# A change to a kernel

A Trainium2 kernel in raw Bass. Each change is traced through the code before it is run; then its result is given, and at the end why.

## The inputs

From the reference program:

~~~python
D_MODEL = 1024
BATCH = 1
SEQ = 512
DEPTH = 2
DEC_BATCH = 8
DEC_SEQ = 1
PAST_LEN = 512
PAGE_SIZE = 128
N_MIXERS = 2
N_HEADS = 16
HEAD_DIM = D_MODEL // N_HEADS
D_FF = 2816
CONV_WIDTH = 31
D_PLE = 256
Q_BLOCK = 128
RMS_EPS = 1e-6
LN_EPS = 1e-5
LOGIT_BIAS_INIT = -7.0
N_ATTN_LAYERS = (DEPTH + 1) // 2
N_CONV_LAYERS = DEPTH // 2
kernel_name = "stickbreaking_conformer_macaron_step"
~~~

The reference program's inputs, by name, type and shape:

~~~text
x_prompt: float32 [1, 512, 1024]
x_sample: float32 [8, 1, 1024]
cache_k: float32 [1, 40, 128, 16, 64]
cache_v: float32 [1, 40, 128, 16, 64]
state_conv: float32 [1, 8, 30, 1024]
page_table: int32 [8, 4]
p_prompt: float32 [2, 1, 512, 256]
p_sample: float32 [2, 8, 1, 256]
norm_ffn1: float32 [2, 1024]
ffn1_wg: float32 [2, 1024, 2816]
ffn1_wu: float32 [2, 1024, 2816]
ffn1_wd: float32 [2, 2816, 1024]
norm_mix: float32 [2, 1024]
attn_w_qkv: float32 [1, 1024, 3072]
attn_q_norm: float32 [1, 64]
attn_k_norm: float32 [1, 64]
attn_logit_bias: float32 [1, 16]
attn_w_o: float32 [1, 1024, 1024]
conv_w_in: float32 [1, 1024, 2048]
conv_w_dw: float32 [1, 31, 1024]
conv_b_dw: float32 [1, 1024]
conv_ln_g: float32 [1, 1024]
conv_ln_b: float32 [1, 1024]
conv_w_out: float32 [1, 1024, 1024]
norm_ffn2: float32 [2, 1024]
ffn2_wg: float32 [2, 1024, 2816]
ffn2_wu: float32 [2, 1024, 2816]
ffn2_wd: float32 [2, 2816, 1024]
norm_ple: float32 [2, 1024]
ple_w_gate: float32 [2, 1024, 1024]
ple_w_proj: float32 [2, 256, 1024]
~~~

## The kernel

This version passes the check below. Parts that the changes do not touch are left out, as marked.

~~~python
from collections import namedtuple
from contextlib import ExitStack
import concourse.bass as bass
from concourse import mybir
F32 = mybir.dt.float32
F32R = mybir.dt.float32r
BF16 = mybir.dt.bfloat16
I32 = mybir.dt.int32
ACT = mybir.ActivationFunctionType
ALU = mybir.AluOpType
AX = mybir.AxisListType
ds = bass.ds
P = 128
D = 1024
KD = D // P
# ... lines 16 to 21 left out
T = TP + NS
HALF = T // 2
# ... lines 24 to 39 left out
BLK = KD // 2 * P
# ... lines 41 to 52 left out
def build(nc, io):
    ctx = ExitStack()
    with ctx:
        def sb(name, shape, dt=F32):
            return ctx.enter_context(nc.sbuf_tensor(name, shape, dt))
        def sem(name):
            return ctx.enter_context(nc.semaphore(name))
        x = sb("x", [P, KD, T])
        w_raw = sb("w_raw", [P, 2, SLAB])
        w_hi = sb("w_hi", [P, 2, KD * P], F32R)
        w_lo = sb("w_lo", [P, 2, KD * P], F32R)
# ... lines 64 to 86 left out
        def phase_memory(start, *specs):
            with ExitStack() as stack:
                if start:
                    stack.enter_context(nc.sbuf_tensor(f"before_{specs[0][0]}", [P, start // 4], F32))
                return [stack.enter_context(nc.sbuf_tensor(n, s, d)) for n, s, d in specs]
# ... lines 92 to 96 left out
        s_act2, wx_hi, s_sum = phase_memory(
            R1, ("s_act2", [P, 2, T], F32), ("wx_hi", [P, 3, BLK], F32R), ("s_sum", [P, 4, BLK], F32))
        wx_lo, wd_hi, wd_lo = phase_memory(
            2 * T * 4 + 7 * BLK * 4, ("wx_lo", [P, 3, BLK], F32R), ("wd_hi", [P, KD * P], F32R), ("wd_lo", [P, KD * P], F32R))
        a_hi, a_lo = phase_memory(RA, ("a_hi", [P, FP, T], F32R), ("a_lo", [P, FP, T], F32R))
        h7_hi, h7_lo, w_raw1, tap4, ident4, diag_made = phase_memory(
            RH, ("h7_hi", [P, 4, 7, HALF], F32R), ("h7_lo", [P, 4, 7, HALF], F32R), ("w_raw1", [P, 8 * HALF], F32),
# ... lines 104 to 112 left out
        y, mean_4, diag4, st_rows, st = phase_memory(
            RH, ("y", [P, KD, T], F32), ("mean_4", [P, T], F32), ("diag4", [P, KD, 4, GROUPS, Q], F32),
            ("st_rows", [4 * PAD, 2, D], F32), ("st", [P, KD, NS, PAD], F32))
# ... lines 116 to 120 left out
        ps = ctx.enter_context(nc.psum_tensor("ps", [P, 4, 2, 512], F32))
# ... lines 122 to 137 left out
        def halves(ap):
            return ap.rearrange("p (b n) -> p b n", b=2)
        def slot(s):
            return ps[:, s, :, 0:HALF]
# ... lines 142 to 146 left out
        slab_used = sem("slab_used")
        evac = sem("evac")
        raw_in = [[sem(f"raw_in{c}{n}") for n in range(2)] for c in range(2)]
        s_sum_ok = sem("s_sum_ok")
        part_hi = sem("part_hi")
        part_lo = sem("part_lo")
        part_mm = sem("part_mm")
        kept_ok = sem("kept_ok")
        block_ok = sem("block_ok")
# ... lines 156 to 162 left out
        h_sum_ok = sem("h_sum_ok")
        h7_hi_ok = sem("h7_hi_ok")
        h7_lo_ok = sem("h7_lo_ok")
# ... lines 166 to 201 left out
        for layer in range(2):
            for name in (("load",) if layer == 0 else ()) + ("up1", "down1", "mix", "mixout", "up2", "down2", "ple"):
# ... lines 204 to 207 left out
                if name[:2] == "up":
# ... lines 209 to 238 left out
        def split_hi(act, n, half, j, cols=KD * P):
            act.wait_ge(slab_in[j], 16 * half + 16)
            if not isinstance(n, int) or n:
                act.wait_ge(slab_used, n - 1)
            act.activation(w_hi[:, j, 0:cols], w_raw[:, j, 0:cols], ACT.Copy).then_inc(slab_hi, 1)
        def split_lo(dve, n, j, cols=KD * P):
            dve.wait_ge(slab_hi, n + 1)
            dve.tensor_tensor(w_lo[:, j, 0:cols], w_raw[:, j, 0:cols], w_hi[:, j, 0:cols].bitcast(F32),
                              ALU.subtract).then_inc(slab_lo, 1)
        def products(pe, out, j, w0, kts, hi, lo, k0, first, last, wait_k=None, token_halves=(0, 1)):
            for k in kts:
# ... lines 250 to 252 left out
                for n, (a, b) in enumerate(((w_hi, hi), (w_hi, lo), (w_lo, hi))):
                    for b_ in token_halves:
                        ins = pe.matmul(out[:, b_, :], a[:, j, w], b[:, k0 + k, b_ * HALF:(b_ + 1) * HALF],
                                        start=(first and k == kts[0] and n == 0),
                                        stop=(last and k == kts[-1] and n == 2))
            return ins
        def x_post_act(act, at_, layer, which, m, m2):
            xm = x[:, ds(m, 1), :].rearrange("p a t -> p (a t)")
            if at_["xt"] or m > 1:
                act.wait_ge(acc_ok, at_["xt"] + m - 1)
            act.wait_ge(evac, at_["tile"] + m + 1)
            act.activation(h_hi[:, ds(m, 1), :].rearrange("p a t -> p (a t)"), xm, ACT.Copy,
                           scale=gain_col(layer, which, m)).then_inc(h_hi_ok, 1)
            act.activation(square[:, m2, :], xm, ACT.Square).then_inc(sq_ok, 1)
        def x_post_dve(dve, at_, layer, which, m):
            dve.wait_ge(h_hi_ok, at_["ht"] + m + 1)
            dve.scalar_tensor_tensor(h_lo[:, ds(m, 1), :].rearrange("p a t -> p (a t)"),
                                     x[:, ds(m, 1), :].rearrange("p a t -> p (a t)"), gain_col(layer, which, m),
                                     h_hi[:, ds(m, 1), :].rearrange("p a t -> p (a t)").bitcast(F32),
                                     ALU.mult, ALU.subtract).then_inc(h_lo_ok, 1)
        def x_add_pool(pool, at_, m, m2, first=False):
            pool.wait_ge(sq_ok, at_["xt"] + m + 1)
            if first:
# ... lines 276 to 278 left out
            else:
                pool.wait_ge(acc_ok, at_["xt"] + m)
                pool.tensor_tensor(sumsq[:, :], sumsq[:, :], square[:, m2, :], ALU.add).then_inc(acc_ok, 1)
        def stat_pe(pe, a, s=3):
            pe.wait_ge(acc_ok, a["xt"])
            for b in range(2):
                ins = pe.matmul(ps[:, s, b, 0:HALF], ones[:, :], sumsq[:, b * HALF:(b + 1) * HALF],
                                start=True, stop=True)
            ins.then_inc(stat_mm, 1)
        def stat_act(act, a, s=3):
            act.preload_act_table_set(LOG_EXP)
            act.wait_ge(stat_mm, a["norm"] + 1)
            act.activation(halves(log_ms[:, :]), slot(s), ACT.Ln, scale=1.0 / D, bias=eps[:, 0:1]).then_inc(log_ok, 1)
            act.wait_ge(log_ok, a["norm"] + 1)
            act.activation(rms[:, :], log_ms[:, :], ACT.Exp, scale=-0.5).then_inc(rms_ok, 1)
        def scaled(dve, out, s, n):
            dve.wait_ge(slab_used, n + 1)
            dve.tensor_tensor(halves(out), slot(s), halves(rms[:, :]), ALU.mult).then_inc(evac, 1)
        def add_to_x(dve, s, n, m, factor):
            dve.wait_ge(slab_used, n + 1)
            xm = x[:, ds(m, 1), :].rearrange("p a (b n) -> p (a b) n", b=2)
            dve.scalar_tensor_tensor(xm, slot(s), factor, xm, ALU.mult, ALU.add).then_inc(evac, 1)
# ... lines 301 to 304 left out
        PLAN = []
        n_down = 0
        for part, pairs in enumerate(PARTS):
            for t in range(2 * pairs):
                q = FIRST[part] + t // 2
                PLAN.append(Step(("gate", "up")[t % 2], 2 * q + t % 2, q, part, 0, KD))
# ... lines 311 to 317 left out
        UPS = [s for s, st in enumerate(PLAN) if st.kind != "down"]
        DOWNS = [s for s, st in enumerate(PLAN) if st.kind == "down"]
        KEPT_DOWNS = len(DOWNS) - KD // 2
# ... lines 321 to 337 stand in the diff
            return len(DOWNS) * fi + d
        def x_part_at(fi, d):
            return 2 * (KEPT_DOWNS * fi + d)
        def ffn_of(fi):
            layer, second = divmod(fi, 2)
            return layer, at[f"up{second + 1}", layer], at[f"down{second + 1}", layer]
        def before_of(fi):
            return at[("load", "mixout", "ple", "mixout")[fi], fi // 2 if fi != 2 else 0]
        def raw(c, n):
            return w_raw1[:, n * KD * P:(n + 1) * KD * P] if c else w_raw[:, n, 0:KD * P]
# ... lines 348 to 363 stand in the diff
        def down_slot(w, wd, st):
# ... lines 365 to 370 stand in the diff
            c = (s_gate2 if st.kind == "gate" else s_up2)
            return c[:, n // 2, n % 2 * HALF:(n % 2 + 1) * HALF]
        def hidden_at(st):
            ql = FP // 2 * (st.part % 2) + 2 * (st.q - FIRST[st.part])
# ... lines 375 to 383 stand in the diff
            act.wait_ge(part_mm, down_mm(fi, len(DOWNS) - 2 + n, 2))
        def up_load(sp, fi, u):
            layer, second = divmod(fi, 2)
            st, c = PLAN[UPS[u]], u % 2
            n_in, n_mix = at[f"up{second + 1}", layer]["slab"], at["mixout", layer]["slab"]
            for n in range(2):
                if u == 0 and fi:
                    sp.wait_ge(slab_lo, n_in - 1 + n)
                elif u == 1 and fi == 2:
                    sp.wait_ge(h7_lo_ok, 12 * fi + 12)
# ... lines 394 to 400 stand in the diff
        def raw_at(fi, u):
            return 16 * ((len(UPS) * fi + u) // 2 + 1)
        def down_load(sp, fi, d):
            layer, second = divmod(fi, 2)
# ... lines 405 to 411 stand in the diff
            else:
                sp.wait_ge(acc_ok, before_of(fi)["xt"] + KD)
            w = io[f"ffn{second + 1}_wd"][layer].rearrange("(k p) f -> p k f", p=P)
# ... lines 415 to 417 left out
        def ffn_sp(sp, fi):
# ... lines 419 to 426 left out
            for u in range(1, len(UPS)):
                if u + 2 < len(UPS):
                    up_load(sp, fi, u + 2)
                if UPS[u] + 1 < STEPS and PLAN[UPS[u] + 1].part < LAST and PLAN[UPS[u] + 1].kind == "down" and d < KEPT_DOWNS:
                    down_load(sp, fi, d)
                    d += 1
            for d in range(KEPT_DOWNS, len(DOWNS)):
# ... lines 434 to 442 stand in the diff
                    if u:
# ... lines 444 to 451 stand in the diff
            b = before_of(fi)
            for m in range(KD):
                x_add_pool(pool, b, m, m % 2, m == 0)
# ... lines 455 to 461 left out
        def mixed_act(act, fi, m):
# ... lines 463 to 465 left out
            xm = x[:, m, :]
            if m and n == 0:
                act.wait_ge(h7_lo_ok, 12 * fi + 3 * i)
            if fi == 2:
# ... lines 470 to 490 stand in the diff
            def lo(r, a, b):
                dve.wait_ge(h7_hi_ok, 12 * fi + 3 * i + r)
                dve.tensor_tensor(h7_lo[:, i, a:b, :], st[:, a + (a > 0):b + (a > 0), :], h7_hi[:, i, a:b, :].bitcast(F32),
# ... lines 494 to 522 stand in the diff
            st = PLAN[DOWNS[d]]
            if st.part == LAST:
                act.wait_ge(last_in[st.i], 16 * fi + 16)
# ... lines 526 to 532 stand in the diff
                act.wait_ge(part_mm, down_mm(fi, d - 1, 2))
            act.activation(down_slot(w_hi, wd_hi, st), down_raw(st), ACT.Copy).then_inc(down_hi, 1)
        def down_lo_dve(dve, fi, d):
            st = PLAN[DOWNS[d]]
            dve.wait_ge(down_hi, down_at(fi, d) + 1)
            dve.tensor_tensor(down_slot(w_lo, wd_lo, st), down_raw(st), down_slot(w_hi, wd_hi, st).bitcast(F32),
                              ALU.subtract).then_inc(down_lo, 1)
        def ffn_act(act, fi):
            layer, second = divmod(fi, 2)
# ... lines 542 to 548 stand in the diff
                    act.wait_ge(prod_ok, up["hid"] + st.q)
                act.activation(s_act2[:, :, :], s_gate2, ACT.Silu).then_inc(act_fn, 1)
            def ahead(u, *parts):
                for r in parts:
                    if u < len(UPS):
                        up_hi(act, fi, u, r)
# ... lines 555 to 566 stand in the diff
                    behind = PLAN[s + 1] if PLAN[s + 1].kind == "down" else None
                    if s == 0:
                        act.wait_ge(h7_lo_ok, 12 * fi + 12)
# ... lines 570 to 589 stand in the diff
                    if st.kind == "up":
                        act.wait_ge(prod_ok, up["hid"] + st.q + 1)
                        act.activation(a_hi[:, hidden_at(st), :], s_up2, ACT.Copy).then_inc(a_hi_ok, 1)
                elif st.part == LAST:
# ... lines 594 to 602 left out
        def ffn_add(dve, fi, st, n):
            dve.wait_ge(part_mm, down_mm(fi, st.n, n + 1))
            xm = halves(x[:, 2 * st.i + n, :])
            dve.scalar_tensor_tensor(xm, down_bank(st, n), 0.5, xm, ALU.mult, ALU.add).then_inc(
                evac if st.part == LAST else x_part, 1)
        def ffn_dve(dve, fi):
            layer, second = divmod(fi, 2)
            _, up, down = ffn_of(fi)
            b = before_of(fi)
            def ahead(u, *parts):
                for r in parts:
                    if u < len(UPS):
                        up_lo(dve, fi, u, r)
# ... lines 616 to 629 stand in the diff
                    dve.wait_ge(act_fn, up["fn"] + st.q + 1)
                    dve.tensor_tensor(s_up2, s_act2[:, :, :], s_up2, ALU.mult).then_inc(prod_ok, 1)
            def hidden_lo(st):
                dve.wait_ge(a_hi_ok, up["hid"] + st.q + 1)
                dve.tensor_tensor(a_lo[:, hidden_at(st), :], s_up2, a_hi[:, hidden_at(st), :].bitcast(F32),
                                  ALU.subtract).then_inc(a_lo_ok, 1)
            def x_added(m):
                if fi in (1, 3):
                    add_to_x(dve, m % 2, b["slab"] + m, m, 1.0)
            if fi == 2:
# ... lines 640 to 655 stand in the diff
                    ffn_add(dve, fi, PLAN[s - 1], 1)
                if st.kind != "down":
                    behind = PLAN[s + 1] if PLAN[s + 1].kind == "down" else None
                    sums(u + 1, 0, 2)
# ... lines 660 to 679 stand in the diff
                        ffn_add(dve, fi, behind, 0)
                    if final:
                        down_lo_dve(dve, fi, KEPT_DOWNS + 1)
                    if st.kind == "up":
                        hidden_lo(st)
                elif st.part == LAST:
# ... lines 686 to 690 left out
                        ffn_add(dve, fi, st, 1)
                    if st.i < 2:
# ... lines 693 to 718 stand in the diff
                    c = (2 * k + n) * P
                    for j, (a, h) in enumerate(((w[0], a_hi), (w[0], a_lo), (w[1], a_hi))):
                        for b in range(2):
                            ins = pe.matmul(down_bank(st, n)[:, b, :], a[:, c:c + P],
                                            h[:, hidden_k(st, k), b * HALF:(b + 1) * HALF], start=k == 0 and j == 0,
                                            stop=k == st.kt - 1 and j == 2)
                return ins
            def down(st):
                d = st.n
                if d == 0:
                    pe.wait_ge(evac, up["tile"])
                    pe.wait_ge(rms_ok, up["norm"] + 1)
                elif st.part < LAST:
# ... lines 732 to 737 stand in the diff
                    pe.wait_ge(evac, down_tile + 2 * st.i - 2)
                pe.wait_ge(down_lo, down_at(fi, d) + 1)
                last_q = FIRST[st.part] + PARTS[st.part] - 1
                if st.part == LAST and st.i == 0:
                    pe.wait_ge(a_lo_ok, up["hid"] + last_q)
                    for n in range(2):
                        down_part(st, n, range(st.kt - 2))
                    pe.wait_ge(a_lo_ok, up["hid"] + last_q + 1)
                    for n in range(2):
                        down_part(st, n, range(st.kt - 2, st.kt)).then_inc(part_mm, 1)
                else:
                    if st.i == 0:
                        pe.wait_ge(a_lo_ok, up["hid"] + last_q + 1)
                    for n in range(2):
                        down_part(st, n, range(st.kt)).then_inc(part_mm, 1)
            down_tile = ffn_of(fi)[2]["tile"]
            for s, st in enumerate(PLAN):
                if st.kind == "down":
                    down(st)
                    continue
                if s == 0:
                    if fi == 0:
# ... lines 760 to 784 stand in the diff
        def mixout_act(act):
            n0 = at["mixout", 0]["slab"]
# ... lines 787 to 796 left out
        def load_sp(sp):
            sp.dma_start(x_tok[:, :, :], io["x_prompt"][0].rearrange("(n p) f -> p n f", p=P)).then_inc(first_in[0], 16)
            sp.dma_start(xs_tok[:, :], io["x_sample"].rearrange("b a f -> (b a) f")).then_inc(first_in[0], 16)
            for which, name in enumerate(NORMS):
                r = which * 2 * KD
                sp.dma_start(vec_rows[r:r + 2 * KD, :], io[name].rearrange("l (k p) -> (l k) p", p=P)).then_inc(first_in[1], 16)
            for c, name in enumerate(("conv_b_dw", "conv_ln_g", "conv_ln_b")):
# ... lines 804 to 809 left out
            for half in range(2):
                for c, name in enumerate(("attn_q_norm", "attn_k_norm")):
# ... lines 812 to 821 left out
        def load_pool(pool):
# ... lines 823 to 836 left out
            for n, r in enumerate((0, HD)):
# ... lines 838 to 842 left out
            pool.tensor_tensor(head_at[:, :], ident[:, 0:NH], ident[:, Q:Q + NH], ALU.add).then_inc(const_ok, 1)
            for n in (2, 3):
                pool.wait_ge(const_ok, 6 + n)
                pool.tensor_tensor(head_at[:, :], head_at[:, :], ident[:, n * Q:n * Q + NH], ALU.add).then_inc(const_ok, 1)
# ... lines 847 to 850 left out
        def load_pe(pe):
            pe.wait_ge(const_ok, 1)
            pe.wait_ge(first_in[0], 32)
            def turned(m):
                if m >= 2:
                    pe.wait_ge(evac, m - 1)
# ... lines 857 to 872 left out
        def load_dve(dve):
            def x_in(m):
                dve.wait_ge(load_t, m + 1)
                dve.tensor_copy(x[:, m, 0:TP], ps[:, m % 2, 0, :])
                dve.tensor_copy(x[:, m, TP:T], ps[:, m % 2, 1, 0:NS]).then_inc(evac, 1)
# ... lines 878 to 949 left out
        def bank(hp, use):
            r = (USES * hp + use) % 4
            return ps[:, 2 + r // 2, r % 2, :]
        cs_ps = ps[:, 0, 1, HALF:HALF + PG * NH]
# ... lines 954 to 957 left out
        def os_at(b):
            return bank(min(b + 2, NP - 1), OS)[:, 0:KD]
# ... lines 960 to 965 left out
        def attn_sp(sp):
# ... lines 967 to 984 left out
            sp.wait_ge(part_mm, part_at(0, STEPS))
# ... lines 986 to 1026 left out
        def attn_pe(pe):
# ... lines 1028 to 1030 left out
            def whole(n, j, wait_k=None):
                pe.wait_ge(slab_lo, n + 1)
                pe.wait_ge(evac, t0 - n0 + n - 1)
                part(n, j, j, range(KD), wait_k).then_inc(slab_used, 1)
# ... lines 1035 to 1041 left out
            pe.wait_ge(evac, t0)
# ... lines 1043 to 1076 left out
            def v_turned(hp):
                pe.wait_ge(evac, t0 + NP + 2 * hp + 2)
                transposed(v_f, 1, vt_mm)
            def bank_free(hp, use):
                r = USES * hp + use - 4
                if r < 0:
                    return
                hp_, use_ = divmod(r, USES)
                if use_ == OS and hp_ < 2:
                    return bank_free(hp, use - 4)
                if use_ < TURNED:
                    pe.wait_ge(sg_ok, UNITS * hp_ + min(use_, UNITS - 1) + 1)
                elif use_ < OS:
                    pe.wait_ge(at_ok, UNITS * hp_ + use_ - TURNED + 1)
                elif use_ == OS:
                    pe.wait_ge(os_lo_ok, hp_ - 1)
                else:
                    pe.wait_ge(o_lo_ok, hp_ + 1)
# ... lines 1095 to 1178 left out
            def chunk(hp, c):
                s = c // 4
                n = n0 + NP + 2 * hp + 2 + s
                if c % 4 == 0:
                    pe.wait_ge(slab_lo, n + 1)
                    pe.wait_ge(evac, t0 + NP + 2 * hp + 1 + s)
# ... lines 1185 to 1192 left out
                if hp + 1 < NP:
                    ins = part(n, s, s, range(c % 4 * 2, c % 4 * 2 + 2))
                    if c % 4 == 3:
                        ins.then_inc(slab_used, 1)
# ... lines 1197 to 1267 left out
        def attn_out_pe(pe):
# ... lines 1269 to 1273 left out
            for m in range(2):
                products(pe, slot(m), m, 0, range(KD), o_hi, o_lo, 0, True, True, None, (1,)).then_inc(slab_used, 1)
            with pe.Fori(1, KD // 2) as half:
                for j in range(2):
                    m = 2 * half + j
                    pe.wait_ge(slab_lo, n0 + m + 1)
                    pe.wait_ge(evac, t0 + m - 1)
                    products(pe, slot(j), j, 0, range(KD), o_hi, o_lo, 0, True, True).then_inc(slab_used, 1)
        def attn_act(act, prev):
            n0, t0 = M["slab"], M["tile"]
            def squares(m, src, c, t):
                act.wait_ge(evac, t + 1)
                act.activation(square[:, c, :], src[:, :], ACT.Square).then_inc(sq_qk, 1)
            def factor(m, s, dst):
# ... lines 1288 to 1290 left out
                act.activation(halves(log_ms[:, :]), slot(s), ACT.Ln, scale=1.0 / HD, bias=eps[:, 0:1]).then_inc(head_log, 1)
# ... lines 1292 to 1319 left out
            def q_copied():
                for c in range(2):
                    act.wait_ge(qt_mm, c + 1)
                    act.activation(q_row[c], ps[0:NS, 3, c, :], ACT.Copy).then_inc(qt_ok, 1)
            def k_tokens(hp):
# ... lines 1325 to 1327 left out
                act.activation(k_tok[:, :, :].rearrange("p n f -> p (n f)"), flat(0), ACT.Copy).then_inc(kt_ok, 1)
                act.activation(kvs_tok[:, 0, :], ps[0:NS, 0, 1, 0:P], ACT.Copy).then_inc(kt_ok, 1)
# ... lines 1330 to 1334 left out
            def v_tokens(hp):
# ... lines 1336 to 1340 left out
                act.activation(v_tok[hp % 2].rearrange("p n f -> p (n f)"), flat(1), ACT.Copy).then_inc(vt_ok, 1)
                act.activation(kvs_tok[:, 1, :], ps[0:NS, 1, 1, 0:P], ACT.Copy).then_inc(vt_ok, 1)
# ... lines 1343 to 1363 left out
            def turned(hp, u):
# ... lines 1365 to 1373 left out
                act.activation(dst, src, ACT.Copy).then_inc(at_ok, 1)
# ... lines 1375 to 1389 left out
            def sample_hi(b):
                act.wait_ge(os_mm, b + 1)
                act.activation(sample_at(o_hi, b), os_at(b), ACT.Copy).then_inc(os_hi_ok, 1)
# ... lines 1393 to 1400 left out
            def pair_out(hp):
                act.wait_ge(o_mm, hp + 1)
                act.activation(o_hi[:, ds(hp, 1), 0:TP].rearrange("p a t -> p (a t)"), bank(hp, OUT),
                               ACT.Copy).then_inc(o_hi_ok, 1)
# ... lines 1405 to 1450 left out
        def attn_dve(dve, prev_evac, prev_lo):
# ... lines 1452 to 1456 left out
            def q_normed(m, j):
                dve.wait_ge(evac, t0 + m + 1)
# ... lines 1459 to 1486 left out
            def ready(hp):
                dve.wait_ge(evac, t0 + NP + 2 * hp + 1)
# ... lines 1489 to 1505 left out
            def page_scores(b, g):
# ... lines 1507 to 1516 left out
                dve.tensor_reduce(zs[:, b % 2, g, :], kc[:, g, :].rearrange("p (h d) -> p h d", d=HD),
                                  AX.X, ALU.add).then_inc(zs_ok, 1)
            def page_bias(b):
                z = zs[:, b % 2, :, :]
                dve.wait_ge(zs_ok, 5 * b + 4)
                dve.tensor_tensor(z, z, bias[:, :].unsqueeze(1).broadcast_to([P, PG, NH]), ALU.add).then_inc(zs_ok, 1)
            def page_sums(b):
# ... lines 1524 to 1526 left out
                dve.scalar_tensor_tensor(sps[:, :, :], zs[:, b % 2, :, :], 0.0, ls[:, :, :],
                                         ALU.max, ALU.add).then_inc(zw_ok, 1)
                dve.wait_ge(zw_ok, 4 * b + 1)
                dve.tensor_tensor(runs[:, 1, :], sps[:, 2, :], sps[:, 3, :], ALU.add).then_inc(zw_ok, 1)
                dve.tensor_copy(runs[:, 2, :], sps[:, 3, :])
                dve.wait_ge(zw_ok, 4 * b + 2)
                dve.tensor_tensor(runs[:, 0, :], runs[:, 1, :], sps[:, 1, :], ALU.add).then_inc(zw_ok, 1)
            def page_weights(b):
                z = zs[:, b % 2, :, :].rearrange("p g c -> p (g c)")
                dve.wait_ge(cs_mm, b + 1)
                dve.tensor_tensor(z, z, cs_ps, ALU.subtract).then_inc(zw_ok, 1)
# ... lines 1538 to 1547 left out
            def sample_lo(b):
                dve.wait_ge(os_hi_ok, b + 1)
                dve.tensor_tensor(sample_at(o_lo, b), os_at(b), sample_at(o_hi, b).bitcast(F32),
                                  ALU.subtract).then_inc(os_lo_ok, 1)
# ... lines 1552 to 1754 left out
        def conv_out_pe(pe):
            n0, t0 = CO["slab"], CO["tile"]
            pe.wait_ge(tail_ok, 1)
            def add(s, kk, m):
# ... lines 1759 to 1791 left out
        def conv_out_dve(dve):
            n0 = CO["slab"]
            def add(m):
# ... lines 1795 to 1799 left out
                xm = halves(x[:, m, :])
# ... lines 1801 to 1817 left out
        def conv_act(act, prev):
# ... lines 1819 to 1830 left out
            def squared(k):
                act.wait_ge(dev_ok, k + 1)
                if k >= 2:
                    act.wait_ge(d_sum_ok, k - 1)
                act.activation(square[:, k % 2, :], dev[:, :], ACT.Square).then_inc(ysq_ok, 1)
# ... lines 1836 to 2178 left out
        block = ctx.enter_context(nc.Block())
# ... lines 2180 to 2214 left out
        after = {}
# ... lines 2216 to 2281 left out
~~~

## The check

Each version is built for the chip and then run in the instruction-level simulator with its race detector on. The run must end, and the outputs must be finite and agree with the reference within bounds. A version can fail by a data race, a semaphore race, a deadlock, NaN or inf, wrong values, a read of memory that it has not written, or a refusal by the build. The simulator fills memory that was never written with NaN and refuses most reads of bytes that still belong to an earlier tile.

## Change 1, to the kernel above

~~~diff
--- before.py
+++ after.py
@@ -321,17 +321,21 @@
         def part_at(fi, s):
             return sum(2 if st.kind == "down" else 7 for st in PLAN) * fi + sum(2 if st.kind == "down" else 7 for st in PLAN[:s])
         def up_mm(fi, u, p):
-            return part_at(fi, UPS[u]) + p
+            return part_at(fi, UPS[u]) + (p + 1 if u else DONE_0[p])
+        def slot_free(fi, u, r):
+            return part_at(fi, UPS[u]) + SLOT_FREE[u > 0][r]
         def down_mm(fi, d, n):
             return part_at(fi, DOWNS[d]) + n
         def split_at(fi, u):
             return 6 * (len(UPS) * fi + u)
+        def split_done(fi, u, r):
+            return split_at(fi, u) + 1 + (r if u else ORDER_0.index(r))
         def sum_at(fi, u):
             return 4 * (len(UPS) * fi + u)
         def kept_at(fi, u):
-            return 3 * (len(UPS) * fi + u)
+            return 4 * (len(UPS) * fi + u)
         def block_at(fi, u):
-            return 5 * (len(UPS) * fi + u)
+            return (3 * len(UPS) + 2) * fi + 3 * u + (2 if u else 0)
         def scale_at(fi, u):
             return len(UPS) * fi + u
         def down_at(fi, d):
@@ -348,16 +352,16 @@
         def quarter(c, n, odd):
             return raw(c, n).rearrange("p (k o c) -> p k o c", o=2, c=P)[:, :, odd, :]
         def slot_of(hi, wx, r):
-            if r in (1, 2, 3):
-                return wx[:, r - 1, :]
-            return (hi[:, 0, :], hi[:, 1, 0:BLK], hi[:, 1, BLK:])[(0, 4, 5).index(r)]
+            if r in (2, 4, 5):
+                return wx[:, (2, 4, 5).index(r), :]
+            return (hi[:, 0, :], hi[:, 1, 0:BLK], hi[:, 1, BLK:])[(0, 1, 3).index(r)]
         def split_source(u, r):
-            if r in (1, 2, 3, 5):
-                return s_sum[:, (1, 2, 3, 5).index(r), :]
-            return quarter(u % 2, 1, 1) if r == 4 else raw(u % 2, 0)
+            if 0 < r < 5:
+                return s_sum[:, SUM[r - 1], :]
+            return quarter(u % 2, 1, 1) if r == 5 else raw(u % 2, 0)
         def split_target(hi, wx, r):
             out = slot_of(hi, wx, r)
-            return out.rearrange("p (k c) -> p k c", c=P) if r == 4 else out
+            return out.rearrange("p (k c) -> p k c", c=P) if r == 5 else out
         def down_raw(st):
             cols = 2 * st.kt * P
             return raw(*divmod(st.i, 2))[:, 0:cols] if st.part == LAST else square[:, :, :].rearrange("p b t -> p (b t)")[:, 0:cols]
@@ -365,6 +369,8 @@
             return (w[:, st.i % 2, :] if st.part == LAST else wd[:, :])[:, 0:2 * st.kt * P]
         def bank_of(n):
             return ps[:, 2 + n // 2, n % 2, 0:HALF]
+        def first_bank(p):
+            return {5: ps[:, 0, 0, 0:HALF], 6: bank_of(3)}[p] if p > 4 else bank_of(BANK[p])
         def down_bank(st, n):
             return slot((2 if st.part == LAST and st.i % 2 == 0 else 0) + n)
         def block_of(st, n):
@@ -375,9 +381,14 @@
             return slice(ql, ql + 2)
         def hidden_k(st, k):
             return FP // 2 * (st.part % 2) + k
-        BANK = (0, 1, 2, 3, 0, 1, 2)
-        ROW = (0, 1, 3, 5, 4, 6, 2)
-        READY = (1, 1, 2, 3, 4, 5, 6)
+        SLOT = (0, 0, 1, 2, 3, 4, 5)
+        ORDER_0 = (0, 2, 4, 5, 1, 3)
+        SUM = (1, 0, 2, 3)
+        BANK = (0, 1, 0, 2, 0, 2, 0)
+        ROW = (0, 2, 4, 1, 5, 3, 6)
+        ROW_IN = (1, 1, 2, 2, 3, 3, 3)
+        DONE_0 = (1, 3, 5, 2, 7, 4, 6)
+        SLOT_FREE = ((3, 5, 2, 7, 4, 6), (2, 3, 4, 5, 6, 7))
         def raw_free(sp, fi, n):
             sp.wait_ge(down_lo, down_at(fi, len(DOWNS) - 4 + n) + 1)
         def hi_free(act, fi, n):
@@ -394,7 +405,7 @@
                 elif u == 1 and fi:
                     sp.wait_ge(slab_used, n_mix + 1)
                 elif u > 1:
-                    sp.wait_ge(part_lo, split_at(fi, u - 2) + 5)
+                    sp.wait_ge(part_lo, split_at(fi, u - 2) + 6)
                     sp.wait_ge(s_sum_ok, sum_at(fi, u - 2) + 4)
                 w = io[f"ffn{second + 1}_w{st.kind[0]}"][layer]
                 sp.dma_start(raw(c, n).rearrange("p (k c) -> p k c", k=KD), slab_src(w, 2 * st.q + n)).then_inc(raw_in[c][n], 16)
@@ -405,7 +416,7 @@
             st = PLAN[DOWNS[d]]
             if st.part == LAST:
                 u = len(UPS) - 2 + st.i // 2
-                sp.wait_ge(part_lo, split_at(fi, u) + 5)
+                sp.wait_ge(part_lo, split_at(fi, u) + 6)
                 sp.wait_ge(s_sum_ok, sum_at(fi, u) + 4)
             elif d:
                 sp.wait_ge(down_lo, down_at(fi, d))
@@ -434,9 +445,9 @@
                 down_load(sp, fi, d)
         def sums_dve(dve, fi, u, first, last):
             a11, a12, a21, a22 = (quarter(u % 2, b, o) for b in range(2) for o in range(2))
-            s1, s3, s2, s4 = (s_sum[:, b, :].rearrange("p (k c) -> p k c", c=P) for b in range(4))
-            for b, (out, one, two, op) in list(enumerate(((s1, a21, a22, ALU.add), (s3, a11, a21, ALU.subtract),
-                                                          (s2, s1, a11, ALU.subtract), (s4, a12, s2, ALU.subtract))))[first:last]:
+            s1, s2, s3, s4 = (s_sum[:, b, :].rearrange("p (k c) -> p k c", c=P) for b in range(4))
+            for b, (out, one, two, op) in list(enumerate(((s1, a21, a22, ALU.add), (s2, s1, a11, ALU.subtract),
+                                                          (s3, a11, a21, ALU.subtract), (s4, a12, s2, ALU.subtract))))[first:last]:
                 if b == 0:
                     dve.wait_ge(raw_in[u % 2][0], raw_at(fi, u))
                     dve.wait_ge(raw_in[u % 2][1], raw_at(fi, u))
@@ -444,8 +455,8 @@
                         dve.wait_ge(part_lo, split_at(fi, u - 1) + 6)
                     elif fi:
                         dve.wait_ge(slab_used, at["up1", 1]["slab"] if fi == 2 else at["mixout", fi // 2]["slab"])
-                elif b > 1:
-                    dve.wait_ge(s_sum_ok, sum_at(fi, u) + (1, 3)[b - 2])
+                elif b % 2:
+                    dve.wait_ge(s_sum_ok, sum_at(fi, u) + b - b // 2)
                 dve.tensor_tensor(out, one, two, op).then_inc(s_sum_ok, 1)
         def ffn_pool(pool, fi):
             _, _, down = ffn_of(fi)
@@ -470,21 +481,23 @@
                 act.wait_ge(x_new, m + 1)
             else:
                 act.wait_ge(evac, b["tile"] + m + 1)
-            act.activation(st[:, 2 * n:2 * n + 2, :].rearrange("p b t -> p (b t)"), xm, ACT.Copy,
+            act.activation(st[:, 3:5, :] if n else st[:, 0:3:2, :], halves(xm), ACT.Copy,
                            scale=gain_col(layer, 2 * second, m)).then_inc(h_in_ok, 1)
             def squared():
                 if b["xt"] or m > 1:
                     act.wait_ge(acc_ok, b["xt"] + m - 1)
                 act.activation(square[:, m % 2, :], xm, ACT.Square).then_inc(sq_ok, 1)
+            def hi(a, b):
+                act.activation(h7_hi[:, i, a:b, :], st[:, a + (a > 0):b + (a > 0), :], ACT.Copy).then_inc(h7_hi_ok, 1)
             act.wait_ge(h_in_ok, KD * fi + m + 1)
             if n == 0:
-                act.activation(h7_hi[:, i, 0, :], st[:, 0, :], ACT.Copy).then_inc(h7_hi_ok, 1)
-                squared()
+                act.wait_ge(h_sum_ok, 16 * fi + 4 * i + 1)
+                hi(0, 2)
             else:
-                act.activation(h7_hi[:, i, 1:3, :], st[:, 2:4, :], ACT.Copy).then_inc(h7_hi_ok, 1)
+                hi(2, 4)
                 act.wait_ge(h_sum_ok, 16 * fi + 4 * i + 4)
-                act.activation(h7_hi[:, i, 3:7, :], st[:, 4:8, :], ACT.Copy).then_inc(h7_hi_ok, 1)
-                squared()
+                hi(4, 7)
+            squared()
         def mixed_dve(dve, fi, m):
             st = h_sum[fi]
             i, n = divmod(m, 2)
@@ -494,29 +507,29 @@
                                   ALU.subtract).then_inc(h7_lo_ok, 1)
             dve.wait_ge(h_in_ok, KD * fi + m + 1)
             if n == 0:
-                dve.tensor_tensor(st[:, 4, :], st[:, 1, :], st[:, 0, :], ALU.subtract).then_inc(h_sum_ok, 1)
-                lo(1, 0, 1)
+                dve.tensor_tensor(st[:, 1, :], st[:, 2, :], st[:, 0, :], ALU.subtract).then_inc(h_sum_ok, 1)
+                lo(1, 0, 2)
             else:
                 dve.wait_ge(h_sum_ok, 16 * fi + 4 * i + 1)
-                dve.tensor_tensor(st[:, 5, :], st[:, 3, :], st[:, 4, :], ALU.subtract).then_inc(h_sum_ok, 1)
-                dve.tensor_tensor(st[:, 6, :], st[:, 3, :], st[:, 1, :], ALU.subtract).then_inc(h_sum_ok, 1)
+                dve.tensor_tensor(st[:, 5, :], st[:, 4, :], st[:, 1, :], ALU.subtract).then_inc(h_sum_ok, 1)
+                dve.tensor_tensor(st[:, 6, :], st[:, 4, :], st[:, 2, :], ALU.subtract).then_inc(h_sum_ok, 1)
                 dve.wait_ge(h_sum_ok, 16 * fi + 4 * i + 2)
-                dve.tensor_tensor(st[:, 7, :], st[:, 2, :], st[:, 5, :], ALU.subtract).then_inc(h_sum_ok, 1)
-                lo(2, 1, 3)
-                lo(3, 3, 7)
+                dve.tensor_tensor(st[:, 7, :], st[:, 3, :], st[:, 5, :], ALU.subtract).then_inc(h_sum_ok, 1)
+                lo(2, 2, 4)
+                lo(3, 4, 7)
         def up_hi(act, fi, u, r):
-            if r in (0, 4):
-                act.wait_ge(raw_in[u % 2][r // 4], raw_at(fi, u))
+            if r in (0, 5):
+                act.wait_ge(raw_in[u % 2][r // 5], raw_at(fi, u))
             else:
-                act.wait_ge(s_sum_ok, sum_at(fi, u) + (1, 2, 3, 5).index(r) + 1)
+                act.wait_ge(s_sum_ok, sum_at(fi, u) + SUM[r - 1] + 1)
             n_in = ffn_of(fi)[1]["slab"]
             if u:
-                act.wait_ge(part_mm, up_mm(fi, u - 1, r + 2))
-            elif r in (0, 4) and n_in:
-                act.wait_ge(slab_used, n_in - 1 + r // 4)
+                act.wait_ge(part_mm, slot_free(fi, u - 1, r))
+            elif r in (0, 1, 3) and n_in:
+                act.wait_ge(slab_used, n_in - 1 + (r > 0))
             act.activation(split_target(w_hi, wx_hi, r), split_source(u, r), ACT.Copy).then_inc(part_hi, 1)
         def up_lo(dve, fi, u, r):
-            dve.wait_ge(part_hi, split_at(fi, u) + r + 1)
+            dve.wait_ge(part_hi, split_done(fi, u, r))
             dve.tensor_tensor(split_target(w_lo, wx_lo, r), split_source(u, r), split_target(w_hi, wx_hi, r).bitcast(F32),
                               ALU.subtract).then_inc(part_lo, 1)
         def down_hi_act(act, fi, d):
@@ -526,7 +539,7 @@
             else:
                 act.wait_ge(down_in, 16 * (KEPT_DOWNS * fi + d + 1))
             if st.part == LAST and st.i < 2:
-                act.wait_ge(part_mm, up_mm(fi, len(UPS) - 1, 7 if st.i else 2))
+                act.wait_ge(part_mm, slot_free(fi, len(UPS) - 1, 5 if st.i else 0))
             elif st.part == LAST:
                 act.wait_ge(part_mm, down_mm(fi, d - 2, 2))
             elif d:
@@ -542,7 +555,7 @@
             _, up, down = ffn_of(fi)
             def kept(st, p, n):
                 act.wait_ge(part_mm, up_mm(fi, st.n, p))
-                act.activation(block_of(st, n), bank_of(BANK[p - 1]), ACT.Copy).then_inc(kept_ok, 1)
+                act.activation(block_of(st, n), bank_of(BANK[p]), ACT.Copy).then_inc(kept_ok, 1)
             def silu(st):
                 act.wait_ge(scaled_ok, scale_at(fi, st.n))
                 if st.q:
@@ -555,12 +568,12 @@
             ahead(0, 0)
             if fi == 2:
                 mixed_act(act, fi, KD - 1)
-                ahead(0, 1, 2, 3, 4, 5)
+                ahead(0, 2, 4, 5, 1, 3)
             else:
                 mixed_act(act, fi, KD - 2)
-                ahead(0, 1, 2, 3)
+                ahead(0, 2, 4, 5)
                 mixed_act(act, fi, KD - 1)
-                ahead(0, 4, 5)
+                ahead(0, 1, 3)
             for s, st in enumerate(PLAN):
                 u, final = st.n, st.kind != "down" and st.n == len(UPS) - 1
                 if st.kind != "down":
@@ -570,20 +583,30 @@
                     if st.kind == "up" and s > 1:
                         silu(st)
                         act.wait_ge(a_lo_ok, up["hid"] + st.q)
-                    kept(st, 1, 0)
+                    kept(st, 0, 0)
                     if behind:
                         down_hi_act(act, fi, behind.n)
                     if s == 1:
                         silu(st)
-                    ahead(u + 1, 0)
+                    if s:
+                        ahead(u + 1, 0)
                     if final:
                         down_hi_act(act, fi, KEPT_DOWNS)
+                    kept(st, 2, 1)
+                    if s:
+                        ahead(u + 1, 1)
+                    else:
+                        ahead(u + 1, 0)
                     kept(st, 3, 3)
-                    ahead(u + 1, 1, 2)
-                    kept(st, 5, 1)
-                    ahead(u + 1, 3, 4)
-                    if s == 0:
+                    if s:
+                        ahead(u + 1, 2, 3, 4)
+                    else:
+                        ahead(u + 1, 1, 2)
                         stat_act(act, up, 1)
+                        kept(st, 4, 2)
+                        ahead(u + 1, 3, 4)
+                    if s:
+                        kept(st, 6, 2)
                     ahead(u + 1, 5)
                     if final:
                         down_hi_act(act, fi, KEPT_DOWNS + 1)
@@ -616,14 +639,15 @@
             def sums(u, first, last):
                 if u < len(UPS):
                     sums_dve(dve, fi, u, first, last)
-            def block(st, p, n, bank, other):
+            def block(st, p, n, bank):
                 dve.wait_ge(part_mm, up_mm(fi, st.n, p))
-                dve.tensor_tensor(block_of(st, n), bank_of(bank), block_of(st, other), ALU.add).then_inc(block_ok, 1)
+                dve.tensor_tensor(block_of(st, n), bank, block_of(st, n), ALU.add).then_inc(block_ok, 1)
             def whole_block(st):
                 c = s_gate2 if st.kind == "gate" else s_up2
                 if st.n == 0:
                     dve.wait_ge(rms_ok, up["norm"] + 1)
-                dve.wait_ge(block_ok, block_at(fi, st.n) + 5)
+                dve.wait_ge(kept_ok, kept_at(fi, st.n) + 4)
+                dve.wait_ge(block_ok, block_at(fi, st.n + 1))
                 dve.tensor_tensor(c, c, rms[:, :].unsqueeze(1).broadcast_to([P, 2, T]), ALU.mult).then_inc(scaled_ok, 1)
                 if st.kind == "up":
                     dve.wait_ge(scaled_ok, scale_at(fi, st.n) + 1)
@@ -640,16 +664,16 @@
                 ahead(0, 0)
                 mixed_dve(dve, fi, KD - 1)
                 sums(0, 0, 4)
-                ahead(0, 1, 2, 3, 4, 5)
+                ahead(0, 2, 4, 5, 1, 3)
             else:
                 x_added(KD - 2)
                 ahead(0, 0)
                 mixed_dve(dve, fi, KD - 2)
                 sums(0, 0, 4)
-                ahead(0, 1, 2, 3)
+                ahead(0, 2, 4, 5)
                 x_added(KD - 1)
                 mixed_dve(dve, fi, KD - 1)
-                ahead(0, 4, 5)
+                ahead(0, 1, 3)
             for s, st in enumerate(PLAN):
                 u, final = st.n, st.kind != "down" and st.n == len(UPS) - 1
                 if s and PLAN[s - 1].kind == "down" and PLAN[s - 1].part < LAST:
@@ -660,20 +684,26 @@
                     if behind:
                         down_lo_dve(dve, fi, behind.n)
                     dve.wait_ge(kept_ok, kept_at(fi, u) + 1)
-                    block(st, 2, 0, 1, 0)
+                    block(st, 1, 0, bank_of(1))
                     ahead(u + 1, 0)
                     if final:
                         down_lo_dve(dve, fi, KEPT_DOWNS)
                     sums(u + 1, 2, 4)
                     ahead(u + 1, 1, 2)
                     dve.wait_ge(kept_ok, kept_at(fi, u) + 3)
-                    block(st, 5, 2, 3, 1)
-                    dve.wait_ge(block_ok, block_at(fi, u) + 2)
-                    dve.tensor_tensor(block_of(st, 3), block_of(st, 2), block_of(st, 3), ALU.add).then_inc(block_ok, 1)
-                    ahead(u + 1, 3)
-                    block(st, 6, 2, 1, 2)
-                    ahead(u + 1, 4)
-                    block(st, 7, 1, 2, 1)
+                    if s:
+                        block(st, 4, 3, bank_of(0))
+                        ahead(u + 1, 3)
+                        block(st, 5, 1, bank_of(2))
+                        ahead(u + 1, 4)
+                    else:
+                        block(st, 3, 1, bank_of(2))
+                        dve.wait_ge(block_ok, block_at(fi, u) + 2)
+                        block(st, 5, 1, first_bank(5))
+                        dve.wait_ge(kept_ok, kept_at(fi, u) + 4)
+                        dve.tensor_tensor(block_of(st, 3), block_of(st, 2), block_of(st, 3), ALU.add).then_inc(block_ok, 1)
+                        block(st, 6, 2, first_bank(6))
+                        ahead(u + 1, 3, 4)
                     whole_block(st)
                     ahead(u + 1, 5)
                     if behind:
@@ -693,26 +723,27 @@
                         down_lo_dve(dve, fi, st.n + 2)
         def ffn_pe(pe, fi):
             _, up, down = ffn_of(fi)
-            def product(s, p, ks, start=True, stop=True):
-                out = bank_of(BANK[p])
-                r = (0, 0, 1, 2, 3, 4, 5)[p]
-                w = [slot_of(hi, wx, r) for hi, wx in ((w_hi, wx_hi), (w_lo, wx_lo))]
+            def product(s, p, ks):
+                out = bank_of(BANK[p]) if s else first_bank(p)
+                opens = p in ((0, 1, 3) if s else (0, 1, 3, 5, 6))
+                closes = p in ((1, 5, 6) if s else (1, 3, 4, 5, 6))
+                w = [slot_of(hi, wx, SLOT[p]) for hi, wx in ((w_hi, wx_hi), (w_lo, wx_lo))]
                 at_k = [(2 * k + p if p < 2 else k) * P for k in range(KD // 2)]
                 for k in ks:
                     if s == 0:
-                        pe.wait_ge(h7_lo_ok, 12 * fi + 3 * k + (1, 2, 2, 3, 3, 3, 3)[ROW[p]])
+                        pe.wait_ge(h7_lo_ok, 12 * fi + 3 * k + ROW_IN[ROW[p]])
                     for n, (a, h) in enumerate(((w[0], h7_hi), (w[0], h7_lo), (w[1], h7_hi))):
                         ins = pe.matmul(out, a[:, at_k[k]:at_k[k] + P], h[:, k, ROW[p], :],
-                                        start=start and p < 4 and k == 0 and n == 0 or start and p == 5 and k == 0 and n == 0,
-                                        stop=k == KD // 2 - 1 and n == 2 and p not in (0, 2), skip_group_check=p in (0, 2, 4, 6))
+                                        start=opens and k == 0 and n == 0, stop=closes and k == KD // 2 - 1 and n == 2,
+                                        skip_group_check=not (opens and closes))
                 return ins
             def weights_ready(u, p):
-                pe.wait_ge(part_lo, split_at(fi, u) + READY[p])
+                pe.wait_ge(part_lo, split_done(fi, u, SLOT[p]))
             def bank_free(u, p):
                 if p == 0:
-                    pe.wait_ge(kept_ok, kept_at(fi, u - 1) + 3)
-                elif p < 4:
-                    pe.wait_ge(block_ok, block_at(fi, u - 1) + (4, 5, 2)[p - 1])
+                    pe.wait_ge(kept_ok, kept_at(fi, u - 1) + 4)
+                elif p in (1, 3):
+                    pe.wait_ge(block_ok, block_at(fi, u - 1) + (1, 3 if u > 1 else 2)[p // 2])
             def down_part(st, n, ks):
                 w = [down_slot(hi, wd, st) for hi, wd in ((w_hi, wd_hi), (w_lo, wd_lo))]
                 for k in ks:
@@ -732,6 +763,7 @@
                     pe.wait_ge(x_part, x_part_at(fi, d))
                 elif st.i == 0:
                     pe.wait_ge(block_ok, block_at(fi, len(UPS)))
+                    pe.wait_ge(kept_ok, kept_at(fi, len(UPS)))
                 elif st.i == 1:
                     pe.wait_ge(x_part, x_part_at(fi, KEPT_DOWNS))
                 else:
@@ -760,25 +792,31 @@
                         pe.wait_ge(vec_ok, 4)
                     elif fi == 3:
                         pe.wait_ge(evac, at["mixout", 1]["tile"] + 4)
-                    for p in range(4):
-                        weights_ready(st.n, p)
-                        product(s, p, range(KD // 2 - 1))
-                    for p in range(4):
-                        product(s, p, range(KD // 2 - 1, KD // 2)).then_inc(part_mm, 1)
-                for p in range(4 if s == 0 else 0, 7):
+                    pe.wait_ge(evac, up["tile"] - 1)
+                    early, late = range(KD // 2 - 1), range(KD // 2 - 1, KD // 2)
+                    for p in (0, 1, 3, 5, 6):
+                        weights_ready(0, p)
+                        product(s, p, early)
+                    for p in (0, 3, 1, 5):
+                        product(s, p, late).then_inc(part_mm, 1)
+                    weights_ready(0, 2)
+                    pe.wait_ge(kept_ok, kept_at(fi, 0) + 1)
+                    product(s, 2, range(KD // 2)).then_inc(part_mm, 1)
+                    product(s, 6, late).then_inc(part_mm, 1)
+                    weights_ready(0, 4)
+                    pe.wait_ge(evac, up["tile"])
+                    stat_pe(pe, up, 1)
+                    pe.wait_ge(kept_ok, kept_at(fi, 0) + 2)
+                    product(s, 4, range(KD // 2)).then_inc(part_mm, 1)
+                    continue
+                for p in range(7):
                     weights_ready(st.n, p)
-                    if s:
-                        bank_free(st.n, p)
-                    if p == 4:
-                        pe.wait_ge(kept_ok, kept_at(fi, st.n) + 1)
-                    if p == 5:
-                        pe.wait_ge(block_ok, block_at(fi, st.n) + 1)
+                    bank_free(st.n, p)
+                    if p in (2, 4, 5):
+                        pe.wait_ge(kept_ok, kept_at(fi, st.n) + (1, 2, 3)[(2, 4, 5).index(p)])
                     if p == 6:
-                        pe.wait_ge(kept_ok, kept_at(fi, st.n) + 2)
+                        pe.wait_ge(block_ok, block_at(fi, st.n) + 2)
                     product(s, p, range(KD // 2)).then_inc(part_mm, 1)
-                    if s == 0 and p == 5:
-                        pe.wait_ge(evac, up["tile"])
-                        stat_pe(pe, up, 1)
         def mixout_sp(sp):
             for m in range(2, KD):
                 load_slab(sp, at["mixout", 0]["slab"] + m, m % 2, slab_src(io["attn_w_o"][0], m), KD)
~~~

### Trace

1. Hunks in order.
- Counters: `up_mm` uses `DONE_0`. `slot_free` and `split_done` are new. `kept_at` goes from 3 to 4 per u, and `block_at` becomes `(3*len(UPS)+2)*fi + 3u (+2)`.
- `slot_of`, `split_source`, `split_target`: six weight slots over `w_hi`, `w_lo`, `wx_hi`, `wx_lo`, with the roles renumbered. `first_bank` adds `ps[:,0,0]`.
- Tables `SLOT`, `ORDER_0`, `SUM`, `BANK`, `ROW`, `ROW_IN`, `DONE_0`, `SLOT_FREE`.
- `up_load`, `down_load`: `part_lo` +5 becomes +6.
- `sums_dve`: the sums are reordered.
- `mixed_act`, `mixed_dve`: new layout of `st` and `h7`.
- `up_hi`, `down_hi_act`, `ffn_act`, `ffn_dve`, `ffn_pe`: new order, banks and waits.

2. Weight sums. DVE makes s1=a21+a22, s2=s1-a11, s3=a11-a21, s4=a12-s2 into `s_sum` 0..3. The waits `sum_at + b - b // 2` give 1 for b=1 (s1 done) and 2 for b=3 (s2 done). `SUM=(1,0,2,3)` gives r1=s2, r2=s1, r3=s3, r4=s4, and r5=a22. `up_hi` waits `SUM[r-1]+1`, which is 2,1,3,4. These agree.

3. Token rows. `st[:,0:3:2]` takes b11 in 0 and b12 in 2; `st[:,3:5]` takes b21, b22. Both sides of that copy are [P,2,HALF].
- st1=b12-b11, st5=b22-st1, st6=b22-b12, st7=b21-st5.
- `hi(0,2)` reads st 0:2, `hi(2,4)` reads 3:5, `hi(4,7)` reads 5:8. The rows are thus b11, T1, b21, b22, T2, T3, b21-T2.
- `ROW` then pairs p0 a11·b11, p1 a12·b21, p2 s2·T2, p3 s1·T1, p4 s3·T3, p5 s4·b22, p6 a22·(b21-T2).
- Outputs: C11=p0+p1; C12=p0+p2+p3+p5; C21=p0+p2+p4+p6; C22=p0+p2+p4+p3. The algebra is Winograd's form and correct.

4. Could `h7` reads miss a sum? `hi(0,2)` waits `h_sum_ok` +1, `hi(4,7)` waits +4, and `lo` waits `h7_hi_ok` 1,2,3. There are four sums and three increments per i, matching 16 and 12 per fi. st5 waits +1 for st1; st7 waits +2 for st5. `ROW_IN` by row is 1,1,2,2,3,3,3, equal to the `lo` that writes that row. Overwriting st0/st2 waits `h7_lo_ok` 12fi+3i. DVE's st1 write comes after `h_in_ok`, hence after that wait.

5. First-step PE counts. The late order (0,3,1,5) gives 1,2,3,4, then p2=5, p6=6, p4=7; this is `DONE_0`. Slot frees: r0 after p1=3, r1=5, r2=2, r3=7, r4=4, r5=6, as in `SLOT_FREE[0]`. For u>0 they are 2,3,4,5,6,7. `ORDER_0` matches both `ahead` lists, (0),(2,4,5),(1,3).

6. Banks at s=0. p0, p2, p4 share bank 0; p1 has 1; p3 has 2; p6 has 3; p5 has `ps[:,0,0]`.
- p2 waits kept 1 (copy of p0). p4 waits kept 2 (p0+p2). `kept(st,4,2)` reads p0+p2+p4 after count 7.
- DVE: block0 += bank1 (1); block1 += bank2 (2), with kept 3 already seen, so ACT's read of bank 2 is over; block1 += p5 (3) after waiting 2; kept 4; block3 = block2+block3 (4); block2 += p6 (5). Five increments equal `block_at(fi,1)`.
- The last add overwrites block2, which the add before it reads. Both are on DVE, and neither needs the other's result; whether queue order alone is enough here is left open.

7. Banks for s>0. Kept: p0, p0+p2, p3, final bank 0: four.
- p2 waits kept 1; p4 kept 2; p5 kept 3, before adding to bank 2; p6 waits block 2, after `block(st, 4, 3, bank_of(0))` has read bank 0. Block increments are 1,2,3.
- Only p0, p1, p3 open. A start clears its own 2 KiB bank, and no two open groups share one, so p2, p4, p6 add on set bits.
- Reopening: p0 waits kept 4; p1 waits block 1; p3 waits block 3, or 2 at u=1, where bank 2's DVE reader is number 2. For u=1, `(1, 2)[1]` = 2. Right.

8. Is a block scaled too soon? `whole_block` waits kept 4 and `block_at(n+1)`, covering ACT's late block2 copy. The next `kept` into `s_up2` stands behind `a_lo_ok`; into `s_gate2`, behind `prod_ok`, which DVE raises after the silu.

9. `ps[:,0,0]` is the new first-step target. `pe.wait_ge(evac, up["tile"] - 1)` stands before it.
- fi=0: `x_in(m)` uses slot m%2, so with the last tile m=7 in slot 1, m=6 has freed slot 0.
- fi=1 and 3: `x_added` uses `m % 2`, same result.
- fi=2: the ple tiles' slots are left out; this cannot be settled here.
- A later writer is the first down, slot 0. Its `a_lo_ok` wait comes from `hidden_lo`, after the step-0 block reads on DVE.
- Stats go to slot 1 after `evac` `up["tile"]`, another bank.

10. Weight-slot starts at u=0. r5 now writes `wx_hi[:,2]` waiting only on `raw_in`. Could that region still be in use? r2 precedes it on ACT and waits s1, which follows the `slab_used` wait in `sums_dve`. Closed by queue order plus that wait. r1 and r3 sit in `w_hi[:,1]` and wait `n_in`; r0 waits `n_in - 1`.

11. Raw reuse. r5 reads raw n=1 last, so +6 in `up_load` and `down_load` is needed. At u=0 count 6 also includes r5 and r0. For LAST downs, i=0 overwrites slot r0 after count 2; i=1 overwrites r1 and r3 (frees 3 and 5) and waits 7. Safe.

12. Deadlock at s=0. ACT: kept0, kept(p2), ahead(1,0), kept(p3), ahead(1,1,2), stat, kept(p4), ahead(1,3,4), ahead(1,5).
- PE reaches p2 with kept 1 and split 5, p6 freely, then the stat, then p4 with kept 2 and split 6. None needs u=1 splits.
- DVE: `sums(1,0,2)`, block0, ahead 0, sums 2..4, ahead 1,2, then kept 3. ACT's r1 needs s2 (already made) and part 5; r2 needs s1 and part 2. Kept 4 needs the stat, whose `evac` and `acc_ok` precede this loop or come from Pool. No cycle.

13. Deadlock at s>0. PE p6 needs block 2. DVE reaches it after ahead 1,2, which needs ACT past kept(p3), count 4. ACT's r4 needs p5 (count 6), which needs kept 3, already given. DVE's ahead 3 needs r3 after count 5. `kept(st, 6, 2)` follows p6. It runs through, with the final downs too: `down_hi_act` for i=0 follows kept 0, and DVE asks for it after block 1.

14. End of the FFN. The first LAST down writes slot 2, banks 0 and 1 of `bank_of`, and waits `block_at(len(UPS))` and the added `kept_at(len(UPS))`, covering ACT's final bank 0 read. Bank 3's read at u=0 (block 5) is covered too. `block_at(fi+1,0)` equals `block_at(fi,len(UPS))`.

15. Builder flags: groups that do not both open and close in one product skip the check; p1, and the first step's p3, p5, p6, open and close in their own banks. Operands stay legal: at most one PSUM input per DVE instruction, SBUF outputs.

16. Weighing. No printed line gives a fault. The riskiest new access is p5's early write to `ps[:,0,0]`, closed by `pe.wait_ge(evac, up["tile"] - 1)` for fi 0, 1, 3. The unseen ple slots leave a small risk of a race at fi=2. The forecast is a pass.

Verdict before the run: it passes the check (chance of passing: 82 in 100).

### Result

The version passed the check. It also gave the right result on a Trainium2 chip.

## Why change 1 passed

A near version failed with a data race:

~~~text
PsumBankConflict: PSUM bank conflict (core 0): DVE READ(ps) and the earlier Activation READ(ps) both use PSUM bank 4, partitions 0-31, and nothing orders them: the earlier instruction is Activation instruction #43 and engine DVE is only synchronized with Activation instructions through #40.
Prior Instruction I-2470 : ACT Activation wait:S[part_mm]>=7 out=[dt.float32@s_all_set+520:[[2080, 128], [1, 260]]] in=[dt.float32@ps_set+2048:[[4096, 128], [1, 260]], 0, 1, 0] func=ActivationFunctionType.Copy  update:S[kept_ok]++1
[cut]
~~~

From that version to this one:

~~~diff
--- before.py
+++ after.py
@@ -701,6 +701,6 @@
                         dve.wait_ge(block_ok, block_at(fi, u) + 2)
                         block(st, 5, 1, first_bank(5))
-                        block(st, 4, 3, bank_of(0))
                         dve.wait_ge(kept_ok, kept_at(fi, u) + 4)
+                        dve.tensor_tensor(block_of(st, 3), block_of(st, 2), block_of(st, 3), ALU.add).then_inc(block_ok, 1)
                         block(st, 6, 2, first_bank(6))
                         ahead(u + 1, 3, 4)
@@ -743,6 +743,4 @@
                 if p == 0:
                     pe.wait_ge(kept_ok, kept_at(fi, u - 1) + 4)
-                    if u == 1:
-                        pe.wait_ge(block_ok, block_at(fi, 0) + 4)
                 elif p in (1, 3):
                     pe.wait_ge(block_ok, block_at(fi, u - 1) + (1, 3 if u > 1 else 2)[p // 2])
~~~

In the first step, `bank_of(0)` accumulates p0, p2 and p4. After p4 only ACT reads it, through `kept(st, 4, 2)`, which copies the sum to SBUF. DVE also needs that sum for block 3. It takes it from the copy: after `dve.wait_ge(kept_ok, kept_at(fi, u) + 4)` it adds `block_of(st, 2)` to `block_of(st, 3)`.

The near version had `block(st, 4, 3, bank_of(0))` ahead of that wait. It waited only for `DONE_0[4]` = 7, the count that releases ACT's copy. The message matches: ACT waits `S[part_mm]>=7` and reads `ps_set+2048`. That is element 2 × 1024, `ps[:, 2, 0]`, bank 4, which is `bank_of(0)`. DVE was synchronized only through ACT #40, while the copy is #43.

The rule comes from the message and from the Trainium skill's PSUM page: two engines in one bank and quadrant collide even when both only read.

Since DVE no longer reads bank 0 after p4, PE's `kept_at(fi, u - 1) + 4` alone frees it for p0 at u=1, so the dropped `block_at(fi, 0) + 4` wait is not missed.

Later steps keep the direct DVE read safely. DVE has seen kept 3, and p6, which precedes ACT's next read, waits for block 2.

The trace in hindsight. The forecast was right. Step 6 carries the deciding order: kept 4, then "block3 = block2+block3 (4)", an SBUF add. It never asks whether DVE and ACT could both read bank 0 after p4, and step 16 ranks p5's write to `ps[:,0,0]` as riskiest, so the place where the near version broke was passed over.

Step 14 is false in "The first LAST down writes slot 2, banks 0 and 1": `down_bank` gives slot 2 for n=0 and slot 3 for n=1, so all four `bank_of` banks. The block and kept waits it names cover those as well.

Step 9 left the ple slots at fi=2 open, since those lines are left out; the passing check found no conflict there.

To carry over. When a change reorders PSUM accumulation so that one matmul count releases readers on both ACT and DVE, check that their reads of that bank are ordered with each other, or that one of them reads the SBUF copy after its semaphore.
